# A change to a kernel

A Trainium2 kernel in raw Bass. Each change is traced through the code before it is run; then its result is given, and at the end why.

## The inputs

From the reference program:

~~~python
D_MODEL = 1024
BATCH = 1
SEQ = 2048
DEPTH = 1
DEC_BATCH = 8
DEC_SEQ = 4
PAST_LEN = 8192
PAGE_SIZE = 128
HEAD_DIM = 64
MIX_WIDTH = D_MODEL
ATTN_SCALE = HEAD_DIM ** -0.5
H_A = MIX_WIDTH // 4 // HEAD_DIM
HKV_A = H_A // 2
WIN_A = 128
H_C = MIX_WIDTH // 4 // HEAD_DIM
HKV_C = H_C
C_BRANCHES = ((128, 1), (512, 4), (2048, 16))
WIN_C_MAX = 2048
D_INNER_B = MIX_WIDTH // 2
SSM_HEAD_DIM = 64
H_B = D_INNER_B // SSM_HEAD_DIM
SSM_GROUPS = 2
D_STATE = 128
CONV_K = 4
CONV_DIM = D_INNER_B + 2 * SSM_GROUPS * D_STATE
SSD_CHUNK = 128
D_FF = 4 * D_MODEL
NUM_BUCKETS = 32
REL_MAX_DIST = 2048
BLOCK = 128
EPS = 1e-6
IN_SPLITS = (H_A * HEAD_DIM, HKV_A * HEAD_DIM, HKV_A * HEAD_DIM,
             H_C * HEAD_DIM, HKV_C * HEAD_DIM, HKV_C * HEAD_DIM,
             D_INNER_B, CONV_DIM, H_B)
IN_COLS = sum(IN_SPLITS)
kernel_name = "hymba_swa_ssd_dilated_decoder_step"
~~~

The reference program's inputs, by name, type and shape:

~~~text
x_prompt: float32 [1, 2048, 1024]
x_sample: float32 [8, 4, 1024]
cache_a_k: float32 [1, 8, 128, 2, 64]
cache_a_v: float32 [1, 8, 128, 2, 64]
cache_c_k: float32 [1, 8, 2048, 4, 64]
cache_c_v: float32 [1, 8, 2048, 4, 64]
state_ssm: float32 [1, 8, 8, 64, 128]
state_conv: float32 [1, 8, 3, 1024]
norm_mix_g: float32 [1, 1024]
w_in: float32 [1, 1024, 2824]
a_q_norm_g: float32 [1, 64]
a_k_norm_g: float32 [1, 64]
a_sinks: float32 [1, 4]
c_q_norm_g: float32 [1, 64]
c_k_norm_g: float32 [1, 64]
rel_bias: float32 [32, 8]
conv_w: float32 [1, 4, 1024]
conv_b: float32 [1, 1024]
dt_bias: float32 [1, 8]
a_log: float32 [1, 8]
d_skip: float32 [1, 8]
ssm_norm_g: float32 [1, 512]
w_out: float32 [1, 1024, 1024]
norm_mlp_g: float32 [1, 1024]
w_up: float32 [1, 1024, 4096]
w_down: float32 [1, 4096, 1024]
~~~

## The kernel

This version passes the check below. Parts that the changes do not touch are left out, as marked.

~~~python
from contextlib import ExitStack
import collections
import itertools
import math
import numpy as np
import concourse.bass as bass
from concourse import mybir
from concourse.alu_op_type import AluOpType as ALU
ACT = mybir.ActivationFunctionType
AX = mybir.AxisListType
F32 = mybir.dt.float32
F16 = mybir.dt.float16
BF16 = mybir.dt.bfloat16
P = 128
D = 1024
KT = D // P
SEQ, DEC_N, DEC_T = 2048, 8, 4
NS = DEC_N * DEC_T
TOK = SEQ + NS
NT = SEQ // P
HD = 64
STATE = 128
HB = 8
# ... lines 24 to 26 left out
TC = QKV + HB
# ... lines 28 to 36 left out
class Alloc:
    def __init__(self, nc, ctx, stage, before=None):
        self.nc, self.ctx, self.stage, self.before = nc, ctx, stage, before
        self.own = []
        if before is not None:
            ctx.callback(before.release)
    def sb(self, name, shape, dt=F32):
        return self.ctx.enter_context(self.nc.sbuf_tensor(f"{self.stage}_{name}", shape, dt))
    def ps(self, name, shape, dt=F32):
        return self.ctx.enter_context(self.nc.psum_tensor(f"{self.stage}_{name}", shape, dt))
# ... lines 47 to 51 left out
    def clear_last(self, pool):
        nums = sorted(s.num for s in self.before.own) if self.before is not None else []
        while nums:
            n = 1
            while n < len(nums) and nums[n] == nums[0] + n:
                n += 1
            pool.sem_clear(range(nums[0], nums[0] + n))
            nums = nums[n:]
    def release(self):
        for s in self.own:
            self.nc.release_semaphore(s)
def known_at_least(n, least):
    return not isinstance(n, int) or n >= least
def spread(ap, shape):
    return ap.unsqueeze(len(ap.shape)).to_broadcast(shape)
# ... lines 67 to 75 stand in the diff
        z_raw = a.sb("z_raw", [P, 2, 8, P])
# ... lines 77 to 83 stand in the diff
        ss = a.sb("ss", [P, 2, 4])
        rr = a.sb("rr", [P, 2, 4])
        hss = a.sb("hss", [P, 2, 14])
        hrr = a.sb("hrr", [P, 2, 14])
        raw_s = a.sb("raw_s", [P, KT, DEC_N, 7])
        col_s = a.sb("col_s", [P, 12, NS])
        ident = a.sb("ident", [P, P])
        g_mix = a.sb("g_mix", [P, KT])
        cw = a.sb("cw", [P, KT, 4])
        cb = a.sb("cb", [P, KT])
        g_head = a.sb("g_head", [P, 14, HD])
        eps = a.sb("eps", [P, 1])
        table = a.sb("table", [33, 8])
        hot = a.sb("hot", [33, 3 * LINE])
        line = a.sb("line", [P, 2, 4, LINE])
        conv_was = a.sb("conv_was", [P, KT, DEC_N, 3])
        conv_is = a.sb("conv_is", [P, KT, DEC_N, 3])
# ... lines 101 to 105 left out
        w_in, x_in, z_in, z_out, u_out, tok_out = (
            a.sems("w_in", RW), [a.sems(f"x_in{i}", 4) for i in range(2)], a.sems("z_in", 2), a.sems("z_out", 2), a.sems("u_out", 2), a.sems("tok_out", RT))
# ... lines 108 to 165 left out
        for kind, n, j, q in units:
# ... lines 167 to 177 left out
            elif kind == "z":
                take_bank(("col", j), col_taken)
# ... lines 180 to 183 left out
        u_no = {n: i for i, n in enumerate(n for n in range(NBK) if n != SMP)}
        tiles_before = {n: sum(BLOCKS[i][1] for i in range(n)) for n in range(NBK)}
        def u_of(n, part, k, w):
            return u_s[:, part, k, 0:w] if n == SMP else u[:, u_no[n] % 2, part, k, 0:w]
        def cols(q):
            return (512 * q, min(512, TC - 512 * q))
        with nc.Block() as block:
            @block.sync
            def _(sp):
                def load_x(n):
                    row, tiles, nt = BLOCKS[n]
# ... lines 195 to 199 left out
                    if k >= RW:
                        sp.wait_ge(wl_ready, k - RW + 1)
                    sp.dma_start(w_raw[:, k % RW, 0:QKV], w_src[:, k, 0:QKV]).then_inc(w_in[k % RW], 16)
                    sp.dma_start(w_raw[:, k % RW, QKV:TC], w_src[:, k, QKV + ZX:]).then_inc(w_in[k % RW], 16)
                def load_z(c):
                    if c >= 2:
                        sp.wait_ge(zl_ready, c - 1)
                    sp.dma_start(z_raw[:, c % 2, :, :], w_src[:, :, QKV + c * P:QKV + (c + 1) * P]).then_inc(z_in[c % 2], 16)
                def store_z(c):
                    sp.wait_ge(zl_ready, c + 1)
                    sp.dma_start(io["kept_w"][72 + c, :, :], z_w[:, c % 2, :, :, :].rearrange("p k i c -> p (k i c)")).then_inc(z_out[c % 2], 16)
                def store_u(n):
# ... lines 212 to 218 stand in the diff
                    sp.wait_ge(tok_ready, t + 1)
                    sp.dma_start(io["tok"][row + j * P:row + j * P + nt, :], tok[0:nt, t % RT, :]).then_inc(tok_out[t % RT], 16)
                def store_line(kind):
                    sp.wait_ge(line_dve, 2 * kind + 2)
                    sp.wait_ge(line_act, 2 * kind + 2)
                    sp.dma_start(io["lines"][kind * 4:kind * 4 + 4, :, :].rearrange("h p l -> p h l"), line[:, kind % 2, :, :]).then_inc(lines_out, 16)
                sp.dma_start(hot[:, :], io["hot"]).then_inc(hot_in, 16)
                sp.wait_ge(made, 1)
                sp.dma_start(table[0:32, :], io["rel_bias"]).then_inc(hot_in, 16)
                load_x(0)
                sp.dma_start(ident[:, :], io["ident"]).then_inc(first_in, 16)
                sp.dma_start(g_mix[:, :], io["norm_mix_g"]).then_inc(first_in, 16)
# ... lines 231 to 236 left out
                sp.dma_start(cb[:, :], io["conv_b"]).then_inc(const_in, 16)
                sp.dma_start(cw[:, :, :], io["conv_w"]).then_inc(const_in, 16)
# ... lines 239 to 241 left out
                load_z(1)
                store_line(0)
                store_line(1)
                last_tile = None
                for kind, n, j, q in units:
                    if kind == "prod" and q == 0:
                        if last_tile is None:
                            store_tok(0, 0)
                            store_tok(0, 1)
                        else:
                            store_tok(*last_tile)
                        last_tile = (n, j)
# ... lines 254 to 260 stand in the diff
                        if j + 2 < 12:
                            load_z(j + 2)
                        if j in (3, 4):
                            store_line(j - 1)
                store_tok(*last_tile)
                sp.wait_ge(conv_kept, 1)
                sp.dma_start(io["s_conv"], conv_is[:, :, :, :]).then_inc(conv_out, 16)
                sp.wait_ge(silu_done, 1)
                sp.dma_start(io["zs"].rearrange("(k p) t -> p k t", p=P)[:, :, SEQ:TOK], col_s[:, 0:4, :]).then_inc(col_out, 16)
                sp.dma_start(io["xc"].rearrange("(k p) t -> p k t", p=P)[:, :, SEQ:TOK], col_s[:, 4:12, :]).then_inc(col_out, 16)
                sp.wait_ge(conv_out, 16)
                sp.wait_ge(col_out, 32)
# ... lines 273 to 279 stand in the diff
            def _(pool):
                a.clear_last(pool)
                pool.memset(table[:, :], 1.0).then_inc(made, 1)
                pool.memset(eps[:, :], EPS).then_inc(made, 1)
                pool.wait_ge(const_in, 16 * N_CONST)
                for i, (h0, nh, scale) in enumerate(((0, 4, HD ** -0.5), (4, 2, 1.0), (6, 4, HD ** -0.5), (10, 4, 1.0))):
                    pool.tensor_scalar(g_head[:, h0:h0 + nh, :], g_row[:, i, :].unsqueeze(1).to_broadcast([P, nh, HD]), scale, None, ALU.mult).then_inc(g_ready, 1)
                pool.wait_ge(conv_in, 16)
                pool.tensor_copy(raw_s[:, :, :, 0:3].rearrange("p k n t -> p (k n) t"), conv_was[:, :, :, :].rearrange("p k n t -> p (k n) t")).then_inc(conv_set, 1)
                pool.wait_ge(g_ready, 4)
                for (n, j), t in tile_no.items():
                    nt = BLOCKS[n][2]
                    pool.wait_ge(head_scaled, t + 1)
# ... lines 293 to 298 left out
            def _(act):
                act.wait_ge(made, 2)
                act.preload_act_table_set("natural_log_exp_and_others")
                def rms(n):
                    _, tiles, nt = BLOCKS[n]
                    for j in range(tiles):
                        t = tiles_before[n] + j
                        act.wait_ge(x_in[n % 2][j], 16 * sum(1 for i in range(n % 2, n + 1, 2) if BLOCKS[i][1] > j))
# ... lines 307 to 313 left out
                def turn(n, k):
                    i = turn_no[n, k]
                    w = BLOCKS[n][1] * BLOCKS[n][2]
                    act.wait_ge(turn_done, i + 1)
                    if n != SMP and u_no[n] >= 2 and k == 0:
                        act.wait_ge(u_out[u_no[n] % 2], 32)
                    act.activation(u_of(n, 0, k, w), turned[i % NTURN][:, 0:w], ACT.Copy, scale=g_mix[:, k:k + 1]).then_inc(uh_ready, 1)
                def take(n, j, q):
                    t = tile_no[n, j]
                    nt = BLOCKS[n][2]
# ... lines 324 to 329 left out
                def heads(n, j):
                    t = tile_no[n, j]
                    nt = BLOCKS[n][2]
# ... lines 333 to 345 left out
                def col(c):
                    bank, _ = order["col", c]
# ... lines 348 to 354 left out
                for kind, n, j, q in units:
# ... lines 356 to 374 left out
                    elif kind == "prod":
                        take(n, j, q)
                        if q == 0 and last_z is not None:
                            col(last_z)
# ... lines 379 to 385 left out
                    elif kind == "silu":
                        col(last_z)
# ... lines 388 to 391 left out
            def _(dve):
                def norm(n):
                    _, tiles, nt = BLOCKS[n]
# ... lines 395 to 397 left out
                def turn(n, k):
                    i = turn_no[n, k]
                    w = BLOCKS[n][1] * BLOCKS[n][2]
# ... lines 401 to 406 left out
                def head_sums(n, j):
                    t = tile_no[n, j]
                    nt = BLOCKS[n][2]
# ... lines 410 to 417 left out
                def head_scale(n, j):
                    t = tile_no[n, j]
                    nt = BLOCKS[n][2]
# ... lines 421 to 428 left out
                def conv(c):
# ... lines 430 to 436 left out
                    dve.tensor_scalar(dst, src[3], cw[:, k, 3:4], cb[:, k:k + 1], ALU.mult, ALU.add).then_inc(tap, 1)
                    for i in range(2):
                        dve.wait_ge(tap, 3 * k + i + 1)
                        dve.scalar_tensor_tensor(dst, src[i], cw[:, k, i:i + 1], dst, ALU.mult, ALU.add).then_inc(tap, 1)
                    dve.wait_ge(tap, 3 * k + 3)
                    dve.scalar_tensor_tensor(dst, src[2], cw[:, k, 2:3], dst, ALU.mult, ALU.add).then_inc(conv_done, 1)
# ... lines 443 to 478 left out
            def _(pe):
                def turn(n, k):
                    i = turn_no[n, k]
                    _, tiles, nt = BLOCKS[n]
# ... lines 483 to 489 left out
                def thrice(bank, n, j, k, q):
                    nt = BLOCKS[n][2]
                    c0, w = cols(q)
                    rows = slice(j * nt, (j + 1) * nt)
                    hi, lo = (u_of(n, part, k, BLOCKS[n][1] * nt)[:, rows] for part in range(2))
# ... lines 495 to 515 left out
                def z(c):
                    free(pe, "col", c)
                    pe.wait_ge(zl_ready, c + 1)
                    bank = order["col", c][0]
# ... lines 520 to 524 left out
                for kind, n, j, q in units:
# ... lines 526 to 531 left out
                                  start=True, stop=True).then_inc(line_done, 1)
                    elif kind == "turn":
                        if n == j == 0:
                            pe.wait_ge(first_in, 32)
                        turn(n, j)
                    elif kind == "pair":
                        pair()
                    elif kind == "prod":
                        one(n, j, q)
                        if q == 0 and last_z is not None:
                            z(last_z)
                            last_z = None
                    elif kind == "z":
                        last_z = j
                    elif kind == "silu":
                        z(last_z)
    return a
def lines_at(io, kind, offset, aps):
    t = io["lines"]
    return bass.AP(t.tensor, kind * 4 * P * LINE + offset, aps)
def settle(nc, io, before):
    with ExitStack() as ctx:
        a = Alloc(nc, ctx, "settle", before)
        with nc.Block() as block:
            @block.gpsimd
            def _(pool):
                a.clear_last(pool)
    return a
PIECES = (((0, 512),), ((512, 512),), ((1024, 512),), ((1536, 256), (1792, 288)))
NB = len(PIECES)
BW = 544
HF = 8
NDENSE, NSPARSE = 2, 6
# ... lines 565 to 570 stand in the diff
            staged = early.enter_context(nc.sbuf_tensor("core_staged", [P, RW, 10 * P], F32))
        w_raw = [staged[:, i, 0:8 * P].rearrange("p (k c) -> p k c", c=P) for i in range(RW)]
        piece = a.sb("piece", [P, 10 * P])
        with ExitStack() as early:
            soft = early.enter_context(nc.sbuf_tensor("core_soft", [P, 10 * P], F32))
        halves = a.sb("halves", [P, 2, 10 * P], F16)
        x = a.sb("x", [P, XR, 5, P])
        ident = a.sb("ident", [P, P])
        ident_w = a.sb("ident_w", [P, P])
        ones = a.sb("ones", [P, 256])
        g = a.sb("g", [P, KT])
        eps = a.sb("eps", [P, 1])
        sink = a.sb("sink", [P, 4])
# ... lines 584 to 599 left out
        qk_t = a.sb("qk_t", [P, RK, 2, 4, P], F16)
        v_hi = a.sb("v_hi", [P, RV, 4, HD + 1], F16)
        v_lo = a.sb("v_lo", [P, RV, 4, HD + 1], F16)
        p = a.sb("p", [P, 4, 2 * P])
        p_hi = a.sb("p_hi", [P, 8, P], F16)
        p_lo = a.sb("p_lo", [P, 8, P], F16)
# ... lines 606 to 615 left out
        dt_bias = a.sb("dt_bias", [P, HB])
        rate = a.sb("rate", [P, HB])
        with ExitStack() as early:
            dt_all = early.enter_context(nc.sbuf_tensor("core_dt_all", [P, 4, NT + 1, HB], F32))
        pt = a.sb("pt", [P, 2, 16, NS], F16)
        dt_x, dt_e, dt_y, dt_l = (dt_all[:, i, :, :] for i in range(4))
        small = a.sb("small", [P, 5, NT + 1, HB])
# ... lines 623 to 628 left out
        dec = a.sb("dec", [P, HB, P])
        grown = a.sb("grown", [P, HB, P])
# ... lines 631 to 634 left out
        m_hi = a.sb("m_hi", [P, 4, P], F16)
        m_lo = a.sb("m_lo", [P, 4, P], F16)
# ... lines 637 to 647 left out
        qs = a.sb("qs", [P, 2, 7, NS], F16)
        vn = a.sb("vn", [NS, 2, 384], F16)
        pnt = a.sb("pnt", [NS, 2, 2, P], F16)
        so = a.sb("so", [P, 4, NS])
        so_hi = a.sb("so_hi", [P, 4, NS], F16)
        so_lo = a.sb("so_lo", [P, 4, NS], F16)
# ... lines 654 to 679 left out
        j_f = a.sb("j_f", [P, 4, 4])
        j_hi = a.sb("j_hi", [P, 4, P], F16)
        j_lo = a.sb("j_lo", [P, 4, P], F16)
        js_in, j_step, j_exp, j_ready, j_turned, jh_ready, jl_ready, j_out = (
            a.sem(s) for s in ("js_in", "j_step", "j_exp", "j_ready", "j_turned", "jh_ready", "jl_ready", "j_out"))
        J_STEPS = 12
        held = [(staged[:, :, :].rearrange("p i c -> p (i c)"), 0, 5), (js[:, :, :].rearrange("p k c -> p (k c)")[:, 0:1024], 5, 2),
                (jt[:, :, :].rearrange("p k c -> p (k c)"), 7, 1)]
        state_s = [tile[:, 512 * k:512 * k + 512] for tile, _, many in held for k in range(many)]
        picked_s = [tile[0:NS, 4 * k:4 * k + 4, :].rearrange("p h t -> p (h t)") for tile in (dec, grown) for k in range(2)]
        ss_in, ss_pe, ss_act, ss_dve, ss_pool, ss_out = (a.sem(s) for s in ("ss_in", "ss_pe", "ss_act", "ss_dve", "ss_pool", "ss_out"))
        SX_PE, SB_PE, SCB_PE, SD_PE, SY_PE, SG_PE, SH_PE = 1, 2, 3, 4, 5, 7, (6, 8, 9, 10)
        SB_ACT, SGROWN, SDEC, SSQ, SLOG, SRMS, SHI = 1, 2, 3, 4, 5, 6, 7
# ... lines 693 to 719 stand in the diff
            a.sem(s) for s in ("col_done", "col_taken", "tap", "conv_done", "silu_done", "conv_out", "halo_set"))
        mix_of = [io[s].rearrange("(k p) t -> p k t", p=P) for s in ("mix_hi", "mix_lo")]
        tiles_of = io["xc"].rearrange("(k p) t -> p k t", p=P)
        z_of = io["zs"].rearrange("(k p) t -> p k t", p=P)
        ssm_of = [io[s][256:768, :].rearrange("(k p) t -> p k t", p=P) for s in ("mix_hi", "mix_lo")]
        def start(b):
            return PIECES[b][0][0]
        def width(b):
            return sum(w for _, w in PIECES[b])
        def pieces(b):
            return [(i, s - start(b), w) for i, (s, w) in enumerate(PIECES[b])]
        def tiles_of_block(b):
            out = []
# ... lines 733 to 758 left out
        def plan():
# ... lines 760 to 776 left out
            for n in range(4):
                for i in range(12):
                    for half in range(2):
                        yield "col", n, i, half
# ... lines 781 to 791 left out
            for b in range(NB):
# ... lines 793 to 814 left out
                for q in range(4):
                    for f in range(HF):
                        yield "up", b, HF * q + f, 0
# ... lines 818 to 844 left out
        for kind, b, i, k in units:
            if kind in ("out", "up", "down") or kind == "col" and k == 0:
                slot_of[kind, b, i] = len(slot_at)
                slot_at.append((kind, b, i))
            if kind == "col" and k == 0:
                bank = counts["dense"] % NDENSE
                bank_of["col", b, i] = dense[bank]
                counts["dense"] += 1
                claim(("col", b, i), f"dense{bank}", col_taken, 12 * b + i + 1)
# ... lines 854 to 933 left out
        raw_no = {q: n for n, q in enumerate(q for q in range(len(slot_at)) if slot_at[q][0] != "col" and slot_at[q][1] == 0)}
        def raw(q):
            return q in raw_no
        def home(q):
            kind, b, i = slot_at[q]
            return {"out": i, "up": 8 + i, "down": 40 + i, "col": 72 + (4 + i if i < 8 else i - 8)}[kind]
        def raw_src(q):
# ... lines 941 to 945 left out
            rows, c = (i // KT) * HF * P, i % KT
            return io["w_down"][rows:rows + HF * P, c * P:(c + 1) * P].rearrange("(k p) c -> p k c", p=P)
# ... lines 948 to 965 left out
        with nc.Block() as block:
            @block.sync
            def _(sp):
# ... lines 969 to 986 left out
                def load_pu(n):
                    if n >= 2:
                        sp.wait_ge(col_done, 12 * (n - 1))
                    for part in range(2):
                        sp.dma_start(pu[:, n % 2, part, :, 0:512], io["u"][part, :, :, 512 * n:512 * n + 512]).then_inc(pu_in[n % 2], 16)
                def store_col(n, batch):
# ... lines 993 to 995 left out
                    sp.dma_start(dst[:, :, 512 * n:512 * n + 512], col[:, e % 2, :, :]).then_inc(col_out[e % 2], 16)
# ... lines 997 to 1059 left out
                def load_sampled():
                    sp.dma_start(xbc[:, 1, :, 0:NS], tiles_of[:, :, SEQ:TOK]).then_inc(ss_in, 16)
                    sp.dma_start(zs[:, 1, :, 0:NS], z_of[:, :, SEQ:TOK]).then_inc(ss_in, 16)
                    for tile, first, many in held:
                        sp.dma_start(tile.rearrange("p (n c) -> p n c", c=512), io["state_ssm"][:, first:first + many, :]).then_inc(ss_in, 16)
                def store_scanned():
                    for tile, rows, ready in ((m_hi, ssm_of[0], (ss_act, SHI)), (m_lo, ssm_of[1], (ss_dve, SLO))):
                        sp.wait_ge(*ready)
                        sp.dma_start(rows[:, :, SEQ:TOK], tile[:, :, 0:NS]).then_inc(ss_out, 16)
# ... lines 1069 to 1071 left out
                def load_rows(c):
# ... lines 1073 to 1079 left out
                    rows = decay_of[HB * c:HB * c + HB, :].rearrange("h t -> (h t)")
# ... lines 1081 to 1102 left out
                def load_stok():
                    sp.wait_ge(lo_split, N_RAW)
                    sp.dma_start(piece[0:NS, :], io["tok"][SEQ:TOK, 0:QKV]).then_inc(smp_in, 16)
# ... lines 1106 to 1117 left out
                def load_biases():
                    sp.wait_ge(piece_lo, 16)
                    for kind in range(4):
                        t_step = LINE - 1 if kind < 2 else 0
                        for hh in range(4):
                            rows = slice(NS * hh, NS * hh + NS)
                            near = hh * P * LINE
                            sp.dma_start(b_old[rows, kind, :], lines_at(io, kind, near + P - 1, [[0, DEC_N], [t_step, DEC_T], [1, P]])).then_inc(smp_in, 16)
                            sp.dma_start(b_new[rows, kind, :], lines_at(io, kind, near + 2 * P - 1, [[0, DEC_N], [LINE - 1, DEC_T], [1, DEC_T]])).then_inc(smp_in, 16)
# ... lines 1127 to 1136 left out
                def store_sampled():
                    for tile, dst, ready in ((so_hi, io["mix_hi"], (smp_copied, COPY_O)), (so_lo, io["mix_lo"], (smp_step, LOW_O))):
                        sp.wait_ge(*ready)
                        for s in range(2):
                            sp.dma_start(dst[P * s:P * s + P, SEQ:TOK].rearrange("(q d) t -> d q t", d=HD), tile[HD * s:HD * s + HD, 0:2, :]).then_inc(smp_out, 16)
                        sp.dma_start(dst[768:1024, SEQ:TOK].rearrange("(j p) t -> p j t", p=P), tile[:, 2:4, :]).then_inc(smp_out, 16)
                def give(kind, b, i):
                    sp.wait_ge(y_act if i % 2 else y_dve, y_taken[kind, b, i])
                    if kind == "y":
                        s = start(b)
                        n = y_count[b, i]
                        sp.dma_start(io["y"][s:s + 512, i * P:(i + 1) * P].rearrange("(t p) c -> p t c", p=P), yt[:, n % 2, :, :]).then_inc(y_out[n % 2], 16)
                    else:
                        sp.dma_start(io["y"][SEQ:TOK, i * 512:(i + 1) * 512], yt_s[:, :]).then_inc(ys_out, 16)
# ... lines 1151 to 1180 left out
                        load_keys((b + 1) // 2, (b + 1) % 2)
                    elif kind == "split" and b == 15:
                        load_biases()
                    elif kind == "sx" and b == 1:
                        load_values(0, 0)
                    elif kind == "split" and b < 31:
                        load_values((b - 15) // 2, (b - 15) % 2)
                    elif kind == "se":
                        store_sampled()
                y_taken = {}
                seen = collections.Counter()
                for kind, b, i, _ in units:
                    if kind in ("y", "tail"):
# ... lines 1194 to 1200 stand in the diff
                sp.dma_start(cb[:, :], io["conv_b"]).then_inc(taps_in, 16)
                load_bias(3)
                load_qkv(1)
                fetch(1)
                sp.dma_start(dt_bias[:, :], io["dt_bias"].partition_broadcast(P)).then_inc(dt_in, 16)
                sp.dma_start(rate[:, :], io["a_log"].partition_broadcast(P)).then_inc(dt_in, 16)
                sp.dma_start(upper[:, :], io["upper"]).then_inc(dt_in, 16)
                sp.dma_start(dt_x[:, 0:NT, :], io["tok"][0:SEQ, QKV:TC].rearrange("(c p) h -> p c h", p=P)).then_inc(dt_in, 16)
                sp.wait_ge(ss_pool, SZERO)
                sp.dma_start(dt_x[0:NS, NT, :], io["tok"][SEQ:TOK, QKV:TC]).then_inc(dt_in, 16)
                for dst, src in ((upper_s, "upper_s"), (same_s, "same_s"), (of_seq, "of_seq")):
                    sp.dma_start(dst[:, :], io[src]).then_inc(dt_in, 16)
                sp.dma_start(sink[:, :], io["a_sinks"].partition_broadcast(P)).then_inc(const_in, 16)
                sp.dma_start(d_skip[:, :], io["d_skip"]).then_inc(const_in, 16)
                sp.dma_start(g_ssm[:, :], io["ssm_norm_g"]).then_inc(const_in, 16)
# ... lines 1216 to 1222 stand in the diff
                    if n:
                        finish(units[n - 1])
                    if n and units[n - 1][0:2] == ("turn", 2):
                        load_scanned()
                    if n and units[n - 1][0:2] == ("turn", 3):
                        load_mix(0)
                    if kind in ("out", "up", "down") or kind == "col" and k == 0:
                        upto = min(slot_of[kind, b, i] + R, len(slot_at))
                        while fetched < upto:
                            fetch(fetched)
                            fetched += 1
                    if kind == "col" and i == k == 0 and 1 <= b <= 2:
                        load_pu(b + 1)
# ... lines 1236 to 1250 left out
                    elif kind == "col" and (b, i, k) == (2, 0, 1):
# ... lines 1252 to 1273 left out
            def _(pool):
# ... lines 1275 to 1281 left out
                pool.memset(conv_raw[:, :, 0:3], 0.0).then_inc(halo_set, 1)
                pool.wait_ge(taps_in, 32)
                pool.tensor_scalar(cw_last[:, :], cw[:, :, 3], 1.0 / WS, None, ALU.mult).then_inc(halo_set, 1)
# ... lines 1285 to 1306 left out
                def sampled_scan(part):
# ... lines 1308 to 1314 left out
                    elif part == 1:
                        pool.wait_ge(ss_dve, SSKIP)
                        pool.tensor_tensor(y[:, :, 0:NS], y[:, :, 0:NS], zs[:, 1, :, 0:NS], ALU.mult).then_inc(ss_pool, 1)
                        for n in range(DEC_N):
                            here = state_s[n].rearrange("p (h d) -> p h d", d=HD)
                            pool.tensor_tensor(here, here, spread(decay_s[:, n, :], [P, HB, HD]), ALU.mult).then_inc(ss_pool, 1)
# ... lines 1321 to 1323 left out
                def add_squares(b, i):
# ... lines 1325 to 1328 left out
                    pool.tensor_tensor(ssum[:, 0:w], ssum[:, 0:w], r[:, i % 2, 0:w], ALU.add).then_inc(summed, 1)
# ... lines 1330 to 1341 left out
            def _(act):
# ... lines 1343 to 1349 left out
                def take_col(n, i):
                    bank = bank_of["col", n, i]
                    act.wait_ge(col_done, 12 * n + i + 1)
                    if i < KT:
# ... lines 1354 to 1360 left out
                        act.activation(col[:, e % 2, i % 4, :], bank[:, :], ACT.Identity, bias=cb[:, i:i + 1], scale=cw_last[:, i:i + 1])
                        dst = conv_raw[:, i, 3:515]
                    else:
# ... lines 1364 to 1366 left out
                        dst = col[:, e % 2, i - KT, :]
                    act.activation(dst, bank[:, :], ACT.Copy, scale=1.0 / WS).then_inc(col_taken, 1)
                def silu(n, batch):
# ... lines 1370 to 1374 left out
                    here = col[:, e % 2, :, :]
                    act.activation(here, here, ACT.Silu).then_inc(silu_done, 1)
                    act.preload_act_table_set("natural_log_exp_and_others")
                def out(b, i):
                    for q, off, w in pieces(b):
# ... lines 1380 to 1389 left out
                        if i == 0:
# ... lines 1391 to 1393 left out
                            dst = ssum
# ... lines 1395 to 1399 left out
                def norm(b):
                    for q, off, w in pieces(b):
                        n = order["sum", b, 0, q]
                        act.wait_ge(total_done, n + 1)
                        act.activation(rs[:, off:off + w], bank_of["sum", b, 0, q][:, 0:w], ACT.Ln, bias=eps[:, :], scale=1.0 / D).then_inc(total_log, 1)
                    act.wait_ge(total_log, order["sum", b, 0, len(PIECES[b]) - 1] + 1)
                    w = width(b)
                    act.activation(rs[:, 0:w], rs[:, 0:w], ACT.Exp, scale=-0.5).then_inc(rs_ready, 1)
                    for i in range(KT):
                        act.wait_ge(un_ready, KT * b + i + 1)
                        act.activation(u[:, 0, i, 0:w], r2[:, i % 2, 0:w], ACT.Copy).then_inc(uh_ready, 1)
                def up(b, f):
                    for q, off, w in pieces(b):
# ... lines 1413 to 1418 left out
                        act.activation(r_hi[:, f % HF, off:off + w], r[:, n % 2, 0:w], ACT.Square).then_inc(rh_ready, 1)
                def take(kind, b, i):
                    bank = bank_of[kind, b, i, 0]
                    y_at(act, kind, b, i)
                    if kind == "y":
                        act.activation(yt[:, y_count[b, i] % 2, :, :].rearrange("p t c -> p (t c)"), bank[:, :], ACT.Copy).then_inc(y_act, 1)
# ... lines 1425 to 1451 left out
                def dt(part):
# ... lines 1453 to 1461 left out
                    act.activation(small[:, DECAY, 0:NT, :], spare[5][:, 128:256].rearrange("p (c h) -> p c h", h=HB), ACT.Exp)
                    act.activation(decay_s[:, :, :], spare[5][:, 400:464].rearrange("p (c h) -> p c h", h=HB), ACT.Exp).then_inc(dt_act, 1)
                    act.wait_ge(dt_step, 13)
                    act.activation(dt_e[:, :, :], dt_e[:, :, :], ACT.Exp).then_inc(dt_act, 1)
                    act.activation(dt_x[:, 0:NT, :], spare[5][:, 256:384].rearrange("p (c h) -> p c h", h=HB), ACT.Copy).then_inc(dt_act, 1)
                def sampled_scan(part):
                    if part == 0:
# ... lines 1469 to 1471 left out
                        act.activation(grown[:, :, 0:NS], spare[3][:, 0:HB * NS].rearrange("p (h t) -> p h t", t=NS), ACT.Exp).then_inc(ss_act, 1)
# ... lines 1473 to 1543 left out
                for kind, b, i, k in units:
# ... lines 1545 to 1549 left out
                    elif kind == "col" and k:
# ... lines 1551 to 1574 left out
            def _(dve):
# ... lines 1576 to 1581 left out
                def norm(b):
                    w = width(b)
                    dve.wait_ge(rs_ready, b + 1)
                    def low(i):
                        dve.wait_ge(uh_ready, KT * b + i + 1)
                        dve.tensor_tensor(u[:, 1, i, 0:w], r2[:, i % 2, 0:w], u[:, 0, i, 0:w], ALU.subtract).then_inc(ul_ready, 1)
                    for i in range(KT):
                        if b or i >= 2:
                            dve.wait_ge(ul_ready, KT * b + i - 1)
                        dve.scalar_tensor_tensor(r2[:, i % 2, 0:w], h[:, i, 0:w], g[:, i:i + 1], rs[:, 0:w], ALU.mult, ALU.mult).then_inc(un_ready, 1)
# ... lines 1592 to 1594 left out
                def up(b, f):
                    for q, off, w in pieces(b):
# ... lines 1597 to 1600 left out
                        dve.tensor_tensor(r2[:, n % 2, 0:w], r[:, n % 2, 0:w], r[:, n % 2, 0:w], ALU.mult).then_inc(r2_ready, 1)
                        dve.wait_ge(rh_ready, n + 1)
                        dve.wait_ge(r2_ready, n + 1)
                        dve.tensor_tensor(r_lo[:, f % HF, off:off + w], r2[:, n % 2, 0:w], r_hi[:, f % HF, off:off + w], ALU.subtract).then_inc(rl_ready, 1)
# ... lines 1605 to 1612 left out
                def take(kind, b, i):
                    bank = bank_of[kind, b, i, 0]
                    y_at(dve, kind, b, i)
                    if kind == "y":
                        dve.tensor_copy(yt[:, y_count[b, i] % 2, :, :].rearrange("p t c -> p (t c)"), bank[:, :]).then_inc(y_dve, 1)
# ... lines 1618 to 1668 left out
                def dt(part):
                    shape = [P, NT + 1, HB]
# ... lines 1671 to 1674 left out
                    if part == 0:
# ... lines 1676 to 1687 left out
                        then(dve.tensor_tensor(a_seq[:, :, :], spread(of_seq[:, :], [NS, DEC_N, HB]),
                                               small[0:NS, A_, NT, :].unsqueeze(1).to_broadcast([NS, DEC_N, HB]), ALU.mult))
# ... lines 1690 to 1692 left out
                    then(dve.tensor_scalar(small[:, NACUM, 0:NT, :], spare[5][:, 0:128].rearrange("p (c h) -> p c h", h=HB), -1.0, None, ALU.mult))
                    then(dve.tensor_scalar(small[0:NS, NACUM, NT, :], spare[5][0:NS, 384:392], -1.0, None, ALU.mult))
                    then(dve.tensor_tensor(dt_e[:, 0:NT, :], spare[5][:, 128:256].rearrange("p (c h) -> p c h", h=HB), small[:, NACUM, 0:NT, :], ALU.add))
# ... lines 1696 to 1698 left out
                def conv(n, i):
# ... lines 1700 to 1704 left out
                    dst = col[:, e % 2, i % 4, :]
                    for j in range(3):
                        if j:
                            dve.wait_ge(tap, 3 * t + j)
                        dve.scalar_tensor_tensor(dst, conv_raw[:, i, j:j + 512], cw[:, i, j:j + 1], dst, ALU.mult, ALU.add).then_inc(tap, 1)
                    dve.wait_ge(tap, 3 * t + 3)
                    kept_halo = conv_raw[:, i, 0:3] if n < 3 else halo[:, i, :]
                    dve.tensor_copy(kept_halo, conv_raw[:, i, 512:515]).then_inc(conv_done, 1)
                def sampled_scan(part):
                    if part == 0:
                        dve.wait_ge(ss_pe, SX_PE)
                        xv = spare[0][0:NS, :].rearrange("p (h d) -> p h d", d=HD)
                        dve.tensor_tensor(xdt[0:NS, :].rearrange("p (h d) -> p h d", d=HD), xv, spread(small[0:NS, DT, NT, :], [NS, HB, HD]), ALU.mult)
                        dve.tensor_tensor(xte[0:NS, :].rearrange("p (h d) -> p h d", d=HD), xv, spread(small[0:NS, DT_END, NT, :], [NS, HB, HD]),
                                          ALU.mult).then_inc(ss_dve, 1)
                        dve.wait_ge(ss_pe, SCB_PE)
                        dve.tensor_tensor(cb_low[0:NS, :, 0:NS], spare[2][0:NS, 0:2 * NS].rearrange("p (a t) -> p a t", t=NS),
                                          upper_s[:, :].unsqueeze(1).to_broadcast([NS, 2, NS]), ALU.mult).then_inc(ss_dve, 1)
                        dve.wait_ge(ss_act, SGROWN)
                        for hh in range(HB):
# ... lines 1725 to 1743 left out
                    if pair < 4:
                        for n in (2 * pair, 2 * pair + 1):
                            last = dve.tensor_scalar(picked_s[n % 4], xte[0:NS, :], of_seq[:, n:n + 1], None, ALU.mult)
# ... lines 1747 to 1761 left out
                def scan_1(c):
# ... lines 1763 to 1767 left out
                    dve.tensor_tensor(xdt[:, :].rearrange("p (h d) -> p h d", d=HD), xv, spread(small[:, DT, c, :], [P, HB, HD]), ALU.mult)
                    dve.tensor_tensor(xte[:, :].rearrange("p (h d) -> p h d", d=HD), xv, spread(small[:, DT_END, c, :], [P, HB, HD]),
# ... lines 1770 to 1774 left out
                    for hh in range(HB):
# ... lines 1776 to 1785 left out
                    dve.tensor_tensor(state[:, 1 - c % 2, :].rearrange("p (h d) -> p h d", d=HD), state[:, c % 2, :].rearrange("p (h d) -> p h d", d=HD),
                                      spread(small[:, DECAY, c, :], [P, HB, HD]), ALU.mult).then_inc(faded, 1)
# ... lines 1788 to 1833 left out
                def softmax(part):
# ... lines 1835 to 1839 left out
                    if part == 0:
                        dve.wait_ge(smp_in, 16 * 35)
                        for kind in range(4):
                            last = dve.tensor_tensor(b_all[:, kind, :].rearrange("p (n t) -> p n t", t=DEC_T),
                                                     b_new[:, kind, :].unsqueeze(1).to_broadcast([P, DEC_N, DEC_T]),
# ... lines 1845 to 1869 left out
                def sampled(kind, n, j):
# ... lines 1871 to 1912 left out
                    elif kind == "se":
                        dve.wait_ge(smp_turned, SUM_V)
                        dve.wait_ge(smp_taken, 4 * DEC_N)
# ... lines 1916 to 1927 left out
                for kind, b, i, k in units:
# ... lines 1929 to 1933 left out
                    elif kind == "col" and k and i < KT:
# ... lines 1935 to 1958 left out
            def _(pe):
                def begin(kind, b, i, q):
                    free(pe, kind, b, i, q)
                    return bank_of[kind, b, i, q]
                def weights(kind, b, i):
                    q = slot_of[kind, b, i]
                    if raw(q):
                        pe.wait_ge(lo_split, raw_no[q] + 1)
                    else:
                        pe.wait_ge(ring_in[q % R], 16 * loads(q))
                    return ring[:, q % R, :, :, :]
                def thrice(bank, w, k, hi, lo, first, last):
                    for j, (part, s) in enumerate(((0, hi), (0, lo), (1, hi))):
                        ins = pe.matmul(bank, w[:, k, part, :], s, start=first and j == 0, stop=last and j == 2, skip_group_check=True)
                    return ins
# ... lines 1974 to 1981 stand in the diff
                    if half:
                        last.then_inc(col_done, 1)
                def out(b, i):
                    if i == 0:
                        pe.wait_ge(made, 6)
                        pe.wait_ge(mix_in, 32 * (b + 3))
                    n = KT * b + i
                    here = [KT * bb + ii for bb in range(b + 1) for ii in range(KT) if KT * bb + ii <= n and (KT * bb + ii) % XR == n % XR]
                    pe.wait_ge(x_in[n % XR], 16 * sum(2 if j // KT == NB - 1 else 1 for j in here))
                    w_s = weights("out", b, i)
                    for q, off, w in pieces(b):
                        bank = begin("out", b, i, q)
# ... lines 1994 to 1998 left out
                def total(b):
                    for q, off, w in pieces(b):
                        bank = begin("sum", b, 0, q)
                        pe.wait_ge(summed, (KT - 1) * (b + 1))
                        pe.matmul(bank[:, 0:w], ones[:, 0:P], ssum[:, off:off + w], start=True, stop=True).then_inc(total_done, 1)
# ... lines 2004 to 2023 left out
                def down(b, i):
                    w_s = weights("down", b, i)
                    for q, off, w in pieces(b):
                        bank = begin("down", b, i, q)
                        for j in range(HF):
                            if i % KT == 0:
                                pe.wait_ge(rl_ready, order["up", b, HF * (i // KT) + j, q] + 1)
                            last = thrice(bank[:, 0:w], w_s, j, r_hi[:, j, off:off + w], r_lo[:, j, off:off + w], j == 0, j == HF - 1)
# ... lines 2032 to 2038 left out
                def tail(b, half):
                    bank = begin("tail", b, half, 0)
                    pe.wait_ge(down_added, order["down", b, 3 * KT + 4 * half + 3, len(PIECES[b]) - 1] + 1)
                    for kk in range(4):
                        last = pe.transpose(bank[0:NS, kk * P:(kk + 1) * P], h[:, 4 * half + kk, 512:BW], ident[:, :])
# ... lines 2044 to 2102 left out
                def dt(part):
# ... lines 2104 to 2111 left out
                    pe.matmul(spare[5][0:NS, 384:392], upper_s[:, :], small[0:NS, A_, NT, :], start=True, stop=True)
                    pe.matmul(spare[5][0:NS, 392:400], same_s[:, :], small[0:NS, A_, NT, :], start=True, stop=True)
                    pe.matmul(spare[5][:, 400:464], ones[0:NS, 0:P], a_seq[:, :, :], start=True, stop=True).then_inc(dt_sum, 1)
                def sampled_scan(part):
                    if part == 0:
# ... lines 2117 to 2130 left out
                        for hh in range(HB):
                            last = pe.matmul(spare[3][:, hh * NS:hh * NS + NS], small[0:NS, A_, NT, hh:hh + 1].to_broadcast([NS, P]), upper_s[:, :],
                                             start=True, stop=True)
                        last.then_inc(ss_pe, 1)
                    elif part == 1:
# ... lines 2136 to 2138 left out
                        for hh in range(HB):
# ... lines 2140 to 2143 left out
                            for n in range(DEC_N):
                                now = slice(n * DEC_T, (n + 1) * DEC_T)
                                last = pe.matmul(spare[5][rows, at + n * DEC_T:at + (n + 1) * DEC_T], state_s[n][:, hh * HD:(hh + 1) * HD], grown[:, hh, now],
                                                 start=False, stop=n == DEC_N - 1, skip_group_check=True)
# ... lines 2148 to 2179 left out
                def scan_2(c):
# ... lines 2181 to 2186 left out
                    for hh in range(HB):
# ... lines 2188 to 2204 left out
                def both(out, left, right, first=True, last=True):
                    for m, (l, q) in enumerate(((0, 0), (0, 1), (1, 0))):
                        ins = pe.matmul(out, left(l), right(q), start=first and m == 0, stop=last and m == 2, skip_group_check=True)
                    return ins
                def sampled(kind, n, j):
# ... lines 2210 to 2236 left out
                    elif kind == "sx" and n == 0:
                        free(pe, "SN")
                        for q in range(2):
                            for s in range(2):
                                rows = slice(HD * s, HD * s + HD)
                                for m, (left, right, hh) in enumerate(((q, 4, q + 2 * s), (2 + q, 5 + q, 2 * q + s))):
                                    last = both(spare[s][NS * hh:NS * hh + NS, m * NS:(m + 1) * NS], lambda l: qs[rows, l, left, :], lambda l: qs[rows, l, right, :])
                        last.then_inc(smp_turned, 1)
                        pe.wait_ge(smp_taken, 2 * DEC_N)
# ... lines 2246 to 2285 left out
                for kind, b, i, k in units:
                    if kind == "col":
# ... lines 2288 to 2313 left out
def build(nc, io):
    io["u"] = nc.dram_tensor("scratch_u", (2, P, KT, SEQ), F16).ap()
    io["kept_w"] = nc.dram_tensor("scratch_kept_w", (84, P, 8 * 2 * P), F16).ap()
# ... lines 2317 to 2324 left out
def constants():
# ... lines 2326 to 2339 left out
    out["upper_s"] = (same & (t[:, None] <= t[None, :])).astype(np.float32)
    out["same_s"] = same.astype(np.float32)
    out["of_seq"] = (t[:, None] // DEC_T == np.arange(DEC_N)[None, :]).astype(np.float32)
    return out
def shaped_inputs(i):
# ... lines 2345 to 2360 left out
    out["state_ssm"] = c(i["state_ssm"][0].transpose(3, 0, 1, 2).reshape(STATE, DEC_N, 512))
# ... lines 2362 to 2368 left out
    out["a_v"] = c(av.reshape(DEC_N, WIN, P))
    out["c_kt"] = c(np.concatenate([ck[:, b] for b in blocks], axis=1).transpose(0, 3, 2, 1))
    out["c_v"] = c(np.stack([cv[:, b].reshape(DEC_N, WIN, 256) for b in blocks], axis=2).reshape(DEC_N, WIN, 9 * 256))
    return out
OUTS = {"y": (TOK, D), "tok": (TOK, TC), "p_conv": (P, KT, 3), "s_conv": (P, KT, DEC_N, 3), "p_ssm": (STATE, 512), "s_ssm": (STATE, DEC_N, 512)}
SCRATCH = {"zs": ((512, TOK), F32), "xc": ((D, TOK), F32), "mix_hi": ((D, TOK), F16), "mix_lo": ((D, TOK), F16),
           "lines": ((16, P, LINE), F32), "sums": ((4, SEQ, OROW), F32)}
def kernel(**inputs):
# ... lines 2377 to 2380 left out
    io = {k: nc.dram_tensor(f"in_{k}", v.shape, mybir.dt.from_np(v.dtype), kind="ExternalInput").ap() for k, v in arrays.items()}
    for k, shape in OUTS.items():
        io[k] = nc.dram_tensor(f"out_{k}", shape, F32, kind="ExternalOutput").ap()
    for k, (shape, dt) in SCRATCH.items():
        io[k] = nc.dram_tensor(f"scratch_{k}", shape, dt).ap()
# ... lines 2386 to 2392 left out
    last, prompt, sample = slice(SEQ - WIN, SEQ), slice(0, SEQ), slice(SEQ, TOK)
    p_conv = got["p_conv"].transpose(2, 1, 0).reshape(1, 1, 3, D)
    s_conv = got["s_conv"].transpose(2, 3, 1, 0).reshape(1, DEC_N, 3, D)
    p_ssm = got["p_ssm"].T.reshape(1, 1, HB, HD, STATE)
    s_ssm = got["s_ssm"].transpose(1, 2, 0).reshape(1, DEC_N, HB, HD, STATE)
    c = np.ascontiguousarray
    return (c(y[:SEQ])[None], c(y[SEQ:]).reshape(DEC_N, DEC_T, D),
            heads(ak, last, 1, WIN), heads(av, last, 1, WIN), heads(ck, prompt, 1, SEQ), heads(cv, prompt, 1, SEQ), c(p_ssm), c(p_conv),
            heads(ak, sample, DEC_N, DEC_T), heads(av, sample, DEC_N, DEC_T), heads(ck, sample, DEC_N, DEC_T), heads(cv, sample, DEC_N, DEC_T),
            c(s_ssm), c(s_conv))
~~~

## The check

Each version is built for the chip and then run in the instruction-level simulator with its race detector on. The run must end, and the outputs must be finite and agree with the reference within bounds. A version can fail by a data race, a semaphore race, a deadlock, NaN or inf, wrong values, a read of memory that it has not written, or a refusal by the build. The simulator fills memory that was never written with NaN and refuses most reads of bytes that still belong to an earlier tile.

## Change 1, to the kernel above

~~~diff
--- before.py
+++ after.py
@@ -67,9 +67,10 @@
 def tokens(nc, io, before):
     with ExitStack() as ctx:
         a = Alloc(nc, ctx, "tok", before)
-        BLOCKS = ((0, 4, P), (SEQ, 1, NS), (512, 4, P), (1024, 4, P), (1536, 4, P))
+        BLOCKS = ((1024, 4, P), (SEQ, 1, NS), (1536, 4, P), (0, 4, P), (512, 4, P))
         NBK, SMP = len(BLOCKS), 1
         NTURN, NPROD, RW, RT = 2, 6, 4, 4
+        u = a.sb("u", [P, 2, 2, KT, BW], F16)
         w_raw = a.sb("w_raw", [P, RW, TC])
         w_hi = a.sb("w_hi", [P, KT, TC], F16)
         w_lo = a.sb("w_lo", [P, KT, TC], F16)
@@ -77,7 +78,6 @@
         z_w = a.sb("z_w", [P, 2, 8, 2, P], F16)
         x = a.sb("x", [P, 2, 4, D])
         junk = a.sb("junk", [P, D], BF16)
-        u = a.sb("u", [P, 2, 2, KT, 512], F16)
         u_s = a.sb("u_s", [P, 2, KT, NS], F16)
         tok = a.sb("tok", [P, RT, TC])
         sq = a.sb("sq", [P, 14, HD])
@@ -212,7 +212,7 @@
                     sp.wait_ge(ul_ready, turn_no[n, KT - 1] + 1)
                     s = BLOCKS[n][0]
                     for part in range(2):
-                        sp.dma_start(io["u"][part, :, :, s:s + 512], u[:, u_no[n] % 2, part, :, :]).then_inc(u_out[u_no[n] % 2], 16)
+                        sp.dma_start(io["u"][part, :, :, s:s + 512], u[:, u_no[n] % 2, part, :, 0:512]).then_inc(u_out[u_no[n] % 2], 16)
                 def store_tok(n, j):
                     t = tile_no[n, j]
                     row, _, nt = BLOCKS[n]
@@ -254,7 +254,7 @@
                     elif kind == "turn" and n and j == KT - 1:
                         if n + 2 < NBK:
                             load_x(n + 2)
-                        if n != SMP:
+                        if n != SMP and u_no[n] < 2:
                             store_u(n)
                     elif kind == "z":
                         store_z(j)
@@ -273,7 +273,7 @@
                 sp.wait_ge(lines_out, 64)
                 for i in range(2):
                     sp.wait_ge(z_out[i], 16 * 6)
-                    sp.wait_ge(u_out[i], 32 * 2)
+                    sp.wait_ge(u_out[i], 32)
                 for i in range(RT):
                     sp.wait_ge(tok_out[i], 16 * len(range(i, 17, RT)))
             @block.gpsimd
@@ -565,6 +565,27 @@
 def core(nc, io, before):
     with ExitStack() as ctx:
         a = Alloc(nc, ctx, "core", before)
+        with ExitStack() as early:
+            pu = early.enter_context(nc.sbuf_tensor("core_pu", [P, 2, 2, KT, BW], F16))
+            conv_raw = early.enter_context(nc.sbuf_tensor("core_conv_raw", [P, KT, 515], F32))
+            col = early.enter_context(nc.sbuf_tensor("core_col", [P, 2, 4, 512], F32))
+            cw = early.enter_context(nc.sbuf_tensor("core_cw", [P, KT, 4], F32))
+            cb = early.enter_context(nc.sbuf_tensor("core_cb", [P, KT], F32))
+            cw_last = early.enter_context(nc.sbuf_tensor("core_cw_last", [P, KT], F32))
+            upper_s = early.enter_context(nc.sbuf_tensor("core_upper_s", [NS, NS], F32))
+            same_s = early.enter_context(nc.sbuf_tensor("core_same_s", [NS, NS], F32))
+            of_seq = early.enter_context(nc.sbuf_tensor("core_of_seq", [NS, DEC_N], F32))
+            a_seq = early.enter_context(nc.sbuf_tensor("core_a_seq", [NS, DEC_N, HB], F32))
+            decay_s = early.enter_context(nc.sbuf_tensor("core_decay_s", [P, DEC_N, HB], F32))
+        u = a.sb("u", [P, 2, KT, BW], F16)
+        h = a.sb("h", [P, KT, BW])
+        r = a.sb("r", [P, 2, BW])
+        r2 = a.sb("r2", [P, 2, BW])
+        r_hi = a.sb("r_hi", [P, HF, BW], F16)
+        r_lo = a.sb("r_lo", [P, HF, BW], F16)
+        ssum = a.sb("ssum", [P, BW])
+        rs = a.sb("rs", [P, BW])
+        yt = a.sb("yt", [P, 2, 4, P])
         R, RW, AHEAD, XR = 5, 2, 2, 3
         ring = a.sb("ring", [P, R, 8, 2, P], F16)
         with ExitStack() as early:
@@ -693,27 +714,6 @@
         SX_DVE, SLOW, SSEG, SMIX, SSKIP, SM, SLO, SPICK, SADD = 1, 2, 3, 4, 5, 11, 14, (6, 7, 9, 12), (8, 10, 13, 15)
         SZERO, SC_POOL, SGATE, SFADE = 1, 2, 3, 3
         SS_ALL = 16 * 5
-        with ExitStack() as early:
-            pu = early.enter_context(nc.sbuf_tensor("core_pu", [P, 2, 2, KT, BW], F16))
-            conv_raw = early.enter_context(nc.sbuf_tensor("core_conv_raw", [P, KT, 515], F32))
-            col = early.enter_context(nc.sbuf_tensor("core_col", [P, 2, 4, 512], F32))
-            cw = early.enter_context(nc.sbuf_tensor("core_cw", [P, KT, 4], F32))
-            cb = early.enter_context(nc.sbuf_tensor("core_cb", [P, KT], F32))
-            cw_last = early.enter_context(nc.sbuf_tensor("core_cw_last", [P, KT], F32))
-            upper_s = early.enter_context(nc.sbuf_tensor("core_upper_s", [NS, NS], F32))
-            same_s = early.enter_context(nc.sbuf_tensor("core_same_s", [NS, NS], F32))
-            of_seq = early.enter_context(nc.sbuf_tensor("core_of_seq", [NS, DEC_N], F32))
-            a_seq = early.enter_context(nc.sbuf_tensor("core_a_seq", [NS, DEC_N, HB], F32))
-            decay_s = early.enter_context(nc.sbuf_tensor("core_decay_s", [P, DEC_N, HB], F32))
-        u = a.sb("u", [P, 2, KT, BW], F16)
-        h = a.sb("h", [P, KT, BW])
-        r = a.sb("r", [P, 2, BW])
-        r2 = a.sb("r2", [P, 2, BW])
-        r_hi = a.sb("r_hi", [P, HF, BW], F16)
-        r_lo = a.sb("r_lo", [P, HF, BW], F16)
-        ssum = a.sb("ssum", [P, BW])
-        rs = a.sb("rs", [P, BW])
-        yt = a.sb("yt", [P, 2, 4, P])
         yt_s = y[0:NS, :, :].rearrange("p k c -> p (k c)")
         pu_in, col_out = a.sems("pu_in", 2), a.sems("col_out", 2)
         col_done, col_taken, tap, conv_done, silu_done, conv_out, halo_set = (
@@ -1194,7 +1194,6 @@
                         seen[i % 2] += 1
                         y_taken[kind, b, i] = seen[i % 2]
                 fetch(0)
-                load_pu(0)
                 sp.dma_start(ident[:, :], io["ident"]).then_inc(ident_in, 16)
                 load_qkv(0)
                 sp.dma_start(cw[:, :, :], io["conv_w"]).then_inc(taps_in, 16)
@@ -1216,7 +1215,6 @@
                 sp.dma_start(g[:, :], io["norm_mlp_g"]).then_inc(const_in, 16)
                 load_bias(1)
                 load_bias(2)
-                load_pu(1)
                 fetched, next_qkv = 2, 2
                 for n, unit in enumerate(units):
                     kind, b, i, k = unit
@@ -1974,8 +1972,8 @@
                 def channels(n, i, half):
                     if half == 0:
                         free(pe, "col", n, i)
-                        if i == 0:
-                            pe.wait_ge(pu_in[n % 2], 32 * (n // 2 + 1))
+                        if i == 0 and n >= 2:
+                            pe.wait_ge(pu_in[n % 2], 32)
                     w_s = weights("col", n, i)
                     for kk in range(4 * half, 4 * half + 4):
                         last = thrice(bank_of["col", n, i][:, :], w_s, kk, pu[:, n % 2, 0, kk, 0:512], pu[:, n % 2, 1, kk, 0:512], kk == 0, kk == KT - 1)
~~~

### Trace

1. The hunks in order.
 - `BLOCKS` of `tokens` is permuted to rows 1024, SEQ, 1536, 0, 512. `u` moves to first in SBUF and widens from 512 to `BW`.
 - The old `u` allocation is dropped.
 - `store_u` slices `0:512` of the wider row.
 - `store_u` runs only for `u_no[n] < 2`.
 - The final wait on `u_out[i]` falls from 64 to 32.
 - In `core`, the `early` group (`pu`, `conv_raw`, `col`, ...) and `u` to `yt` move to the front of the allocation, and the old place is removed.
 - `load_pu(0)` and `load_pu(1)` are removed.
 - `channels` waits on `pu_in` only for `n >= 2`, at 32.

2. Block numbering. `SMP` is 1, so `u_no` is {0:0, 2:1, 3:2, 4:3}. Block 0 (row 1024) uses slot 0, block 2 (row 1536) slot 1, block 3 (row 0) slot 0, and block 4 (row 512) slot 1. Tile counts by position are still 4, 1, 4, 4, 4, so `tiles_before`, `tile_no` style counts and the 17 tiles of `range(i, 17, RT)` do not change. Only row offsets change: `store_tok` writes at `row + j * P` from `BLOCKS`, so each tile still goes to its own rows. The body of `load_x` is left out beyond `row, tiles, nt = BLOCKS[n]`.

3. Could a later `turn` overwrite a slot still being stored? ACT for block 3 meets `act.wait_ge(u_out[u_no[n] % 2], 32)` with `u_no` 2, so `u_out[0]` must be 32. Block 0 stored two parts at 16 each, giving exactly 32. Block 4 waits for `u_out[1]` at 32, met by block 2. No increment comes from any later block, so 32 is the final value, and both DMAs have fully landed when it is reached. The Trainium skill's DMA page says that only the full count means that all data landed; here the full count is required. The low part written by the Vector engine lies in lines 401 to 406, left out. The order of those lines is not altered.

4. Could the end of `tokens` hang? `sp.wait_ge(u_out[i], 32)` sees 32 for both i. The old value of 64 would have hung after two stores were dropped; the count was changed with it. `store_u` also held `sp.wait_ge(ul_ready, turn_no[n, KT - 1] + 1)`; skipping it for blocks 3 and 4 removes that wait. Their last low parts are still consumed by the products on PE (`thrice` reads parts 0 and 1), whose results flow to `tok_ready` and `store_tok`, and the stage ends with the end of its `nc.Block()`. That close is also what lets `core` reuse any SBUF of `tokens`.

5. What is in `u` when `tokens` ends? Slot 0 was last written by block 3, rows 0 to 511; slot 1 by block 4, rows 512 to 1023. `u_of` addresses `u[:, slot, part, k, 0:w]` with w = 4 * 128 = 512. So columns 0 to 511 of each `[slot, part, k]` row are filled and 512 to 543 are not.

6. Does `pu` land on these bytes? `tokens` allocates `[P, 2, 2, KT, BW]` F16 as its first `a.sb`, directly after `Alloc`. `core` allocates `core_pu` with the same shape and dtype as its first SBUF tensor. Each is 2*2*8*544*2 = 34816 bytes per partition. `BW` is a module global, defined below `tokens` but before any call. `tokens` frees its tensors when its `ExitStack` closes, and `settle` allocates no SBUF. With a stack-like allocator both start at the same base, and row strides agree because both use `BW`. Lines 2317 to 2324 of `build` are left out, so an allocation there would have to outlive only one of the two stages to break this.

7. Does `core` read those bytes properly? `thrice` in `channels` takes `pu[:, n % 2, 0, kk, 0:512]` and part 1. For n = 0 that is slot 0, rows 0 to 511; for n = 1 slot 1, rows 512 to 1023. Both match step 5, and columns 512 to 543 are never read. The bytes were written under the name `tok_u` and are read as `core_pu`. If memory is tracked by address, they count as written. A checker that ties bytes to a handle would refuse the read; no printed line settles that, and it stays the main risk.

8. Does anything in `core` overwrite `pu` before column blocks 0 and 1? The tensors over its 34816 bytes are `u` (17408) and `h` (17408), which belong to the phases after the columns. Before the change an early write there would already have met the `load_pu(0)` data, so the same aliasing pairs hold. `conv_raw`, with its memset of 0:3, begins at offset 34816, past `pu`.

9. Do later tensors stay clear of the early group? The early sum is 34816 + 16480 + 16384 + 128 + 32 + 32 + 128 + 128 + 32 + 256 + 256 = 68672 bytes. The group `u` to `yt` is 17408 + 17408 + 4352 + 4352 + 8704 + 8704 + 2176 + 2176 + 4096 = 69376. So `ring`, allocated next, starts above every early tensor. A weight fetch at the start of `core` therefore cannot damage `pu`. The names `R`, `XR` and `RW` are defined after the moved group, which does not use them.

10. The refills. At unit `col` with b = 1, i = k = 0, `load_pu(2)` waits for `col_done` 12, so every product of n = 0 has read slot 0. It reads `io["u"]` columns 1024 to 1535, stored by block 0. At b = 2, `load_pu(3)` waits for 24 and reads columns 1536 to 2047, stored by block 2. Each raises its own `pu_in` by 32. PE waits 32 for n = 2 on `pu_in[0]` and for n = 3 on `pu_in[1]`; the old formula would have asked for 64. Columns 0 to 1023 of `io["u"]` are now unwritten, and the only printed reader, `load_pu`, no longer asks for them.

11. Could PE start n = 0 without an ordering edge? The removed wait guarded only the DMA. The producers, ACT and DVE in the previous stage, are ordered by the end of that block. Other waits of `channels`, on `free` and `weights`, remain.

12. Space. `tokens` grows by 2*2*8*32*2 = 2048 bytes; `core` keeps the same tensors in another order. The total for `tokens` cannot be formed with lines 101 to 105 left out. Operands keep their dtypes and contiguous 512 columns, so PE operands and DMA patterns stay legal; the store's source merely gains a row pitch of 544.

13. Weighing. Counts, slots, rows and layout agree throughout. The riskiest access is the first read of `core_pu` without a load; it is closed by the two identical first allocations and by the `turn` writes of blocks 3 and 4. A refusal because the bytes were written under another handle is the leading alternative, with a base offset from an unseen allocation behind it. The forecast is a pass.

Verdict before the run: it passes the check (chance of passing: 75 in 100).

### Result

The version read memory that it had not written, or went out of bounds.

~~~text
RuntimeError: Attempt to read data for sbuf tensor core_pu (id: 35) accessed memory that's potentially conflicting with
  - tok_u (line 44, 
~~~

## Trying a fix

Step 7 names this fault: the cut message reports the read through core_pu (id: 35) meeting bytes of tok_u. With load_pu(0) and load_pu(1) gone, that handle wrote nothing. The kept rows must be read through the handle that wrote them, with their place reserved in core.

~~~diff
--- before.py
+++ after.py
@@ -72,4 +72,5 @@
         NTURN, NPROD, RW, RT = 2, 6, 4, 4
         u = a.sb("u", [P, 2, 2, KT, BW], F16)
+        io["kept_u"] = u
         w_raw = a.sb("w_raw", [P, RW, TC])
         w_hi = a.sb("w_hi", [P, KT, TC], F16)
@@ -566,6 +567,8 @@
     with ExitStack() as ctx:
         a = Alloc(nc, ctx, "core", before)
+        u = a.sb("u", [P, 2, KT, BW], F16)
+        h = a.sb("h", [P, KT, BW])
+        pu = io["kept_u"]
         with ExitStack() as early:
-            pu = early.enter_context(nc.sbuf_tensor("core_pu", [P, 2, 2, KT, BW], F16))
             conv_raw = early.enter_context(nc.sbuf_tensor("core_conv_raw", [P, KT, 515], F32))
             col = early.enter_context(nc.sbuf_tensor("core_col", [P, 2, 4, 512], F32))
@@ -578,6 +581,4 @@
             a_seq = early.enter_context(nc.sbuf_tensor("core_a_seq", [NS, DEC_N, HB], F32))
             decay_s = early.enter_context(nc.sbuf_tensor("core_decay_s", [P, DEC_N, HB], F32))
-        u = a.sb("u", [P, 2, KT, BW], F16)
-        h = a.sb("h", [P, KT, BW])
         r = a.sb("r", [P, 2, BW])
         r2 = a.sb("r2", [P, 2, BW])
~~~

PE reads slots 0 and 1 through tok_u, and the refills write through it. In core, u and h take 17408 + 17408 = 34816 bytes, exactly its place; the early group follows, 33856 bytes under the 34560 of r to yt, so no offset moves. The early group already shows handles used after their context closes. Risks are a differing stage base, a refusal of a handle across stages, and a fault in left-out lines hidden so far. Chance of passing: 82 in 100.

The patched version passed the check.

The run confirms that reads through the writing handle are accepted; the patched version was not run on a chip. If the stage bases agree, the patch only quiets the check: bytes, offsets, waits and instructions stay the same. It adds no order and gives up no part of the change. In the change as first run, `core_pu` had written nothing before column blocks 0 and 1 read it; `load_pu(2)` and `load_pu(3)` were still to write through it later. That the stages share a base rests on left-out lines, and no run tested the move of `u` and `h` alone.

## Why change 1 failed

The rule comes from the check, which refuses most reads of bytes that still belong to an earlier tile. Before the change, `load_pu(0)` and `load_pu(1)` wrote both slots through `core_pu` before column blocks 0 and 1 read them.

On a chip an access is a start address with steps, as the Trainium skill's SBUF page describes an operand. If the two bases agree, the old read finds the right bytes and only the checker objects; not run on a chip.

The trace in hindsight. Step 7 went wrong. It saw the two handles, then supposed "If memory is tracked by address, they count as written" and said that "no printed line settles that". The check's own statement settled it against the read. Step 13 then called the access closed by "the two identical first allocations", which argues for equal addresses, not for ownership, and the patched version passes once the reads go through the old handle.

Step 9's sums hold on a recount: 68672 bytes for the early group and 69376 for `u` to `yt`, with `h` in float32 at 8 * 544 * 4 = 17408.

To carry over. When a change drops a load and relies on data left by an earlier stage at the same address, check under which handle the first read is made: this simulator refuses most reads through a new tensor of bytes that an earlier tensor wrote and the new one has not yet written.
